# A change to a kernel

A Trainium2 kernel in raw Bass. Each change is traced through the code before it is run; then its result is given, and at the end why.

## The inputs

From the reference program:

~~~python
D_MODEL = 1024
BATCH = 1
SEQ = 1024
DEPTH = 1
MIX_WIDTH = D_MODEL
RET_WIDTH = MIX_WIDTH // 2
RET_HEADS = 4
RET_HEAD_DIM = RET_WIDTH // RET_HEADS
SB_WIDTH = MIX_WIDTH - RET_WIDTH
SB_HEADS = 8
SB_HEAD_DIM = SB_WIDTH // SB_HEADS
IN_PROJ_WIDTH = 4 * RET_WIDTH + 3 * SB_WIDTH
RET_CHUNK = 128
SB_BLOCK = 128
ROPE_BASE = 10000.0
N_EXPERTS = 32
TOP_K = 4
D_FF = D_MODEL
SWIGLU_LIMIT = 7.0
SWIGLU_ALPHA = 1.702
MOE_BLOCK = 128
EPS = 1e-6
kernel_name = "hymba_retention_stickbreaking_moe"
_drawn_inputs = setup_inputs
def setup_inputs(seed: int = 0) -> dict:
    key = jax.random.key(seed)
    ks = jax.random.split(key, 16)
    f32 = jnp.float32
    nrm = lambda k, shape, scale: jax.random.normal(k, shape, f32) * scale
    return {
        "x": nrm(ks[0], (BATCH, SEQ, D_MODEL), 1.0),
        "attn_norm_g": 1.0 + nrm(ks[1], (DEPTH, D_MODEL), 0.02),
        "w_in": nrm(ks[2], (DEPTH, D_MODEL, IN_PROJ_WIDTH), D_MODEL ** -0.5),
        "ret_norm_g": 1.0 + nrm(ks[3], (DEPTH, RET_HEADS, RET_HEAD_DIM), 0.02),
        "sb_q_norm_g": 1.0 + nrm(ks[4], (DEPTH, SB_HEAD_DIM), 0.02),
        "sb_k_norm_g": 1.0 + nrm(ks[5], (DEPTH, SB_HEAD_DIM), 0.02),
        "w_out": nrm(ks[6], (DEPTH, MIX_WIDTH, D_MODEL), MIX_WIDTH ** -0.5),
        "ffn_norm_g": 1.0 + nrm(ks[7], (DEPTH, D_MODEL), 0.02),
        "w_router": nrm(ks[8], (DEPTH, D_MODEL, N_EXPERTS), D_MODEL ** -0.5),
        "b_router": nrm(ks[9], (DEPTH, N_EXPERTS), 0.01),
        "w_gate_up": nrm(ks[10], (DEPTH, N_EXPERTS, D_MODEL, 2 * D_FF), D_MODEL ** -0.5),
        "b_gate_up": nrm(ks[11], (DEPTH, N_EXPERTS, 2 * D_FF), 0.02),
        "w_down": nrm(ks[12], (DEPTH, N_EXPERTS, D_FF, D_MODEL), D_FF ** -0.5),
        "b_down": nrm(ks[13], (DEPTH, N_EXPERTS, D_MODEL), 0.02),
    }
def setup_inputs(seed=0):
    import zlib
    import numpy as np
    out = dict(_drawn_inputs(seed))
    spreads = {}
    factors = {'sb_q_norm_g': 3.553,
     'sb_k_norm_g': 3.606,
     'b_gate_up': 5.857,
     'b_down': 6.631,
     'ret_norm_g': 3.289,
     'b_router': 3.039}
    for name, (base, spread) in spreads.items():
        noise = np.random.default_rng([zlib.crc32(name.encode()), seed]).standard_normal(out[name].shape)
        drawn = base * np.exp(spread * noise) if base else spread * noise
        out[name] = __import__('jax').numpy.asarray(drawn.astype(out[name].dtype))
    for name, factor in factors.items():
        out[name] = (out[name] * factor).astype(out[name].dtype)
    return out
~~~

## The kernel

This version passes the check below. Parts that the changes do not touch are left out, as marked.

~~~python
from contextlib import ExitStack
import numpy as np
import concourse.bass as bass
from concourse import mybir
F32 = mybir.dt.float32
U32 = mybir.dt.uint32
I32 = mybir.dt.int32
BF16 = mybir.dt.bfloat16
F32R = mybir.dt.float32r
ALU = mybir.AluOpType
ACT = mybir.ActivationFunctionType
X = mybir.AxisListType.X
P = 128
S = 1024
D = 1024
NT = S // P
KD = D // P
RH = 4
SH = 8
HD = 64
NIN = 3584
CH = 512
# ... lines 23 to 50 stand in the diff
    r, c = np.arange(P)[:, None], np.arange(P)[None, :]
    t[:, C_ID:C_ID + P] = r == c
    t[:, C_MB:C_MB + P] = np.where(r <= c, -BIG, 0.0)
    t[:, C_BO:C_BO + P] = (r // HD) == (c // HD)
# ... lines 55 to 61 stand in the diff
    t[:, C_TIL:C_TIL + NT] = np.arange(NT) * P
    gamma = 1.0 - 2.0 ** (-5.0 - np.arange(RH, dtype=np.float64))
    g = np.log(gamma)[None, None, :]
    t[:, C_GV:C_GV + NT * RH] = np.exp(-(tok[:, :, None] + 1) * g).reshape(P, -1)
# ... lines 66 to 74 left out
def layer(nc, x, attn_norm_g, w_in, ret_norm_g, sb_q_norm_g, sb_k_norm_g, w_out, ffn_norm_g,
          w_router, b_router, w_gate_up, b_gate_up, w_down, b_down, consts, rope, out):
    with ExitStack() as ctx:
# ... lines 78 to 81 left out
        def sem(name):
            return ctx.enter_context(nc.semaphore(name))
        with nc.sbuf_tensor("ring_r", [P, 24576], F32R) as ring_r, nc.sbuf_tensor("hx_r", [P, 8192], F32R) as hx_r, \
                nc.sbuf_tensor("mix_r", [P, 8192], F32R) as mix_r, nc.sbuf_tensor("work_r", [P, 9728], F32R) as work_r:
            pass
        ring = sb("ring", [P, 24576])
        hx = sb("hx", [P, 8192])
        mix = sb("mix", [P, 8192])
        work = sb("work", [P, 9728])
        cst = sb("cst", [P, C_N])
        small = sb("small", [P, 1154])
        bank = [ctx.enter_context(nc.psum_tensor(f"bank{i}", [P, 512], F32)) for i in range(8)]
        xn_dram = nc.dram_tensor("xn_scratch", [S, D], F32, kind="Internal").ap()
        ident = cst[:, C_ID:C_ID + P]
        mask_bias = cst[:, C_MB:C_MB + P]
        block_ones = cst[:, C_BO:C_BO + P]
# ... lines 98 to 104 stand in the diff
        g_v = cst[:, C_GV:C_GV + NT * RH].rearrange("p (i h) -> p i h", h=RH)
        further = cst[:, C_TH:C_TH + NB1]
        iota_x = cst[:, C_IX:C_IX + NX]
        g_o = cst[:, C_GO:C_GO + NT * RH].rearrange("p (i h) -> p i h", h=RH)
        def region(t, at, *shape):
            n = int(np.prod(shape))
            v = t[:, at:at + n]
            if len(shape) == 1:
                return v
            names = "abcd"[:len(shape)]
            return v.rearrange(f"p ({' '.join(names)}) -> p {' '.join(names)}",
                               **{k: s for k, s in zip(names, shape)})
# ... lines 117 to 158 left out
        vecs = small[:, 128:128 + V_N]
# ... lines 160 to 251 left out
        it_step = sem("it_step")
        l_pos = sem("l_pos")
        pool_go = sem("pool_go")
        bias_in = sem("bias_in")
        bias_tr = sem("bias_tr")
        bias_ok = sem("bias_ok")
        gu_in = [sem(f"gu_in{c}") for c in range(4)]
        dn_in = [sem(f"dn_in{c}") for c in range(2)]
        l_hot = sem("l_hot")
        l_id = sem("l_id")
        l_sum = sem("l_sum")
        l_keep = sem("l_keep")
        l_ok = sem("l_ok")
        g_in = sem("g_in")
        g_tr = sem("g_tr")
        g_xT = sem("g_xT")
        m_bias = sem("m_bias")
        m_gu = sem("m_gu")
        m_gate = sem("m_gate")
        m_up = sem("m_up")
        m_sig = sem("m_sig")
# ... lines 273 to 280 stand in the diff
        T_CHUNKS = (0, 1, 3, 4, 5)
        NSLAB = 2 * 7 * CH // SL
        groups = []
# ... lines 284 to 298 left out
        for p in range(SH // 2):
            for i in range(NT):
                for k0 in ((0,) if i < HT else (CH, 0)):
                    k1 = min(k0 + CH, (i + 1) * P)
                    for par in range(2):
                        units.append(dict(p=p, par=par, h=2 * p + par, i=i, k0=k0, n=(k1 - k0) // P, w=k1 - k0,
                                          at=D - (i + 1) * P + k0, row=(2 * (NT * p + i) + par) % 6,
# ... lines 306 to 321 left out
        def split_parts():
            def tile(i, k):
                at = (slice(None), slice(k, k + 4), slice(i * P, (i + 1) * P))
                return mixT[at], mix_hi[at], mix_lo[at]
            yield tile(0, 0)
            for nh in range(2):
                for k in range(KD):
                    at = (slice(None), k, slice(nh * CH, (nh + 1) * CH))
                    yield wo[at], wo_hi[at], wo_lo[at]
                    if nh == 0 and k == 0:
                        yield tile(0, 4)
            for i in range(1, NT):
# ... lines 334 to 383 stand in the diff
        gu_r = w_gate_up[0].rearrange("e (k p) (c n) -> e c p k n", p=P, n=512)
        dn_r = w_down[0].rearrange("e (k p) (c n) -> e c p k n", p=P, n=512)
        @block.sync
        def _(sp_eng):
            e = sp_eng
            def load_vectors():
                e.dma_start(vec_rows[V_AG:V_AG + 8], attn_norm_g[0].rearrange("(k p) -> k p", p=P)).then_inc(vec_in, 16)
                e.dma_start(vec_rows[V_FG:V_FG + 8], ffn_norm_g[0].rearrange("(k p) -> k p", p=P)).then_inc(vec_in, 16)
# ... lines 392 to 423 left out
            for c in range(2):
                e.dma_start(dn_ring[:, :, c * 512:(c + 1) * 512], dn_r[0, c]).then_inc(dn_in[c], 16)
# ... lines 426 to 432 left out
                e.dma_start(gu_ring[:, :, c * 512:(c + 1) * 512], gu_r[0, c]).then_inc(gu_in[c], 16)
            def load_expert(n, x_e):
                for c in range(4):
# ... lines 436 to 442 stand in the diff
            e.wait_ge(it_step, IT_STEPS)
            more = e.value_load(it_i[0:1, 1, NI - 1:NI], min_val=0, max_val=NX - 1)
            with e.If(more > 0):
                with e.Fori(NE, more + NE) as n:
                    load_expert(n, e.value_load(it_i[0:1, 0, bass.ds(n, 1)], min_val=0, max_val=NE - 1))
        @block.gpsimd
        def _(e):
            e.dma_start(brt, b_router.to_broadcast([P, NE])).then_inc(rt_in, 16)
            e.dma_start(wr, w_router[0].rearrange("(k p) n -> p k n", p=P)).then_inc(rt_in, 16)
            for th in range(2):
                for q in range(2 * RH):
                    dst = (rqT if q < RH else rkT)[:, q % RH, :]
                    e.wait_ge(prj_free, NG // 2 * th + q + 1)
                    e.tensor_tensor(dst, dst, prj_tmp[:, q % 2], ALU.add).then_inc(rope_ok, 1)
                for c in range(HT * th, HT * (th + 1)):
# ... lines 458 to 460 left out
                    e.tensor_tensor(ob, ob, rs.unsqueeze(2).to_broadcast([P, RH, P]), ALU.mult).then_inc(r_norm, 1)
            e.wait_ge(r_mix, NT)
            e.wait_ge(prj_free, NG)
            e.memset(dv[0:1, 0], 0.0).then_inc(z_zero, 1)
            e.wait_ge(z_zero, 1)
            for i in range(NT):
# ... lines 467 to 511 stand in the diff
            def square(i):
                e.wait_ge(xt_in[i % HT], 16 * (i // HT + 1))
                if i:
# ... lines 515 to 518 left out
            def upper_slab(j):
                e.wait_ge(win_in[j % 2], 16 * (j // 2 + 1))
                e.activation(w_hi[j % 2], w_raw[j % 2], ACT.Copy).then_inc(ws_hi, 1)
            def upper_tokens(th):
# ... lines 523 to 525 left out
                for k in range(0, KD, 2):
                    e.activation(x_hi[:, k:k + 2], x_raw[:, k:k + 2], ACT.Copy).then_inc(xs_hi, 1)
# ... lines 528 to 590 left out
            def remains(n):
# ... lines 592 to 595 left out
                e.activation(stick[:, n % 4, 0:w], bank[n % 4][:, 0:w], ACT.Sigmoid, scale=-1.0).then_inc(z_not, 1)
            def pair_up(p, j):
                if p >= 2:
                    e.wait_ge(z_ok, PAIR * (p - 1))
                src, upper = ((sqT, q_hi), (skT, k_hi))[j]
                e.activation(upper[p % 2], src[:, p, :], ACT.Copy).then_inc(z_up, 1)
# ... lines 602 to 624 left out
            for raw, upper, _lower in split_parts():
                e.activation(upper, raw, ACT.Copy).then_inc(es_hi, 1)
            for i in range(NT):
# ... lines 628 to 639 left out
                e.activation(xn2[:, i % 2], x2[:, i % 2], ACT.Copy, scale=rstd2[:, i:i + 1]).then_inc(e_norm, 1)
            e.wait_ge(f_step, 1)
            e.activation(f_w, f_w, ACT.Exp).then_inc(f_exp, 1)
# ... lines 643 to 671 stand in the diff
                e.wait_ge(a_norm, i + 1)
                for hf in range(2):
                    m = 2 * i + hf
# ... lines 675 to 683 left out
            e.transpose(bank[3][:, 0:V_N], vec_rows, cst[0:V_N, C_ID:C_ID + V_N]).then_inc(vec_tr, 1)
            def project(g):
# ... lines 686 to 690 left out
                for k in range(KD):
                    if g in (0, NG // 2) and k % 2 == 0:
                        e.wait_ge(xs_lo, 4 * u["th"] + k // 2 + 1)
                    for xs, ws in ((x_hi, w_hi), (x_lo, w_hi), (x_hi, w_lo)):
                        if u["c"] in T_CHUNKS:
                            dst, lhs, rhs = bank[g % 3][:, :], ws[b][:, k, u["s"] * P:(u["s"] + 1) * P], xs[:, k, :]
                        else:
                            dst, lhs, rhs = bank[g % 3][:, 0:SL], xs[:, k, u["s"] * P:(u["s"] + 1) * P], ws[b][:, k, :]
# ... lines 699 to 706 left out
            def retention(th, t):
# ... lines 708 to 715 left out
                if c is not None:
# ... lines 717 to 730 left out
                    for h in range(RH):
                        mm = e.matmul(bank[7][:, h * P:(h + 1) * P], k_tok[:, c % 2, h * P:(h + 1) * P],
                                      rv[:, i, h * P:(h + 1) * P], start=c == 0 and h == 0, stop=True,
                                      skip_group_check=True)
# ... lines 735 to 829 left out
            def out_proj(i):
                for nh in range(2):
# ... lines 832 to 834 left out
                    for k in range(KD):
                        if i == 0:
                            e.wait_ge(es_lo, 10 + k + 1 if nh else (2 if k == 0 else k + 3))
                        elif nh == 0 and k == 0:
                            e.wait_ge(es_lo, 18 + 2 * i)
                        tokens, cols = slice(i * P, (i + 1) * P), slice(nh * CH, (nh + 1) * CH)
# ... lines 841 to 870 left out
            e.matmul(bank[2][:, 0:NT * NE], before_b, f_m.rearrange("p i e -> p (i e)"), start=True, stop=False,
                     skip_group_check=True)
            for j in range(NT - 1):
                n = NT - 1 - j
                mm = e.matmul(bank[2][:, (j + 1) * NE:NT * NE].rearrange("p (i e) -> p i e", e=NE), ones_b,
                              f_m[:, j:j + 1, :].to_broadcast([P, n, NE]), start=False, stop=j == NT - 2,
                              skip_group_check=True)
            for j in range(NT):
# ... lines 879 to 923 stand in the diff
                    e.wait_ge(m_up, n * 8 + (f + 1))
                    for part in range(2):
                        for k in range(KD):
                            mm = e.matmul(bank[f % 2][:, part * CAP:part * CAP + w],
# ... lines 928 to 971 stand in the diff
                        choose(widths[:half])
                    with e.Else():
                        choose(widths[half:])
                choose(WIDTHS)
            e.wait_ge(it_step, 1)
            with e.Fori(0, NE) as n:
                block_pe(n)
            more = e.value_load(it_i[0:1, 1, NI - 1:NI], min_val=0, max_val=NX - 1)
# ... lines 980 to 986 stand in the diff
                e.wait_ge(a_sq, i + 1)
                e.tensor_scalar(ms[:, i:i + 1], ssq[:, i:i + 1], 1.0 / D, EPS, ALU.mult, ALU.add).then_inc(a_ms, 1)
                e.wait_ge(a_root, i + 1)
# ... lines 990 to 993 left out
                e.tensor_scalar(x_norm[i % 2], x_in[i % HT], rstd[:, i:i + 1], None, ALU.mult).then_inc(a_norm, 1)
            def to_raw(i):
                if i >= HT:
                    e.wait_ge(xs_lo, KD // 2)
                for hf in range(2):
                    e.wait_ge(a_tr, 2 * i + hf + 1)
                    g = vecs[:, V_AG + 4 * hf:V_AG + 4 * hf + 4]
                    e.tensor_tensor(x_raw[:, 4 * hf:4 * hf + 4, (i % HT) * P:(i % HT + 1) * P],
                                    bank[4 + (2 * i + hf) % 4][:, :].rearrange("p (k t) -> p k t", t=P),
                                    g.unsqueeze(2).to_broadcast([P, 4, P]), ALU.mult).then_inc(a_hx, 1)
            def lower_slab(j):
                e.wait_ge(ws_hi, j + 1)
                e.tensor_tensor(w_lo[j % 2], w_raw[j % 2], w_hi[j % 2].bitcast(F32), ALU.subtract).then_inc(ws_lo, 1)
            def lower_tokens(th):
                for q in range(KD // 2):
                    e.wait_ge(xs_hi, KD // 2 * th + q + 1)
                    e.tensor_tensor(x_lo[:, 2 * q:2 * q + 2], x_raw[:, 2 * q:2 * q + 2],
                                    x_hi[:, 2 * q:2 * q + 2].bitcast(F32), ALU.subtract).then_inc(xs_lo, 1)
# ... lines 1012 to 1014 left out
            e.tensor_copy(vecs, bank[3][:, 0:V_N]).then_inc(vec_ok, 1)
            e.wait_ge(vec_ok, 1)
            e.tensor_scalar(sbq_g, vecs[:, V_SQ:V_SQ + 1], HD ** -0.5, None, ALU.mult).then_inc(vec_ok, 1)
# ... lines 1018 to 1023 left out
            def qk_norm(q):
                u = groups[QK[q]]
                c, th = u["c"], u["th"]
                dst = (sqT if c == 4 else skT)[:, u["row"], th * CH:(th + 1) * CH]
                gv = sbq_g if c == 4 else vecs[:, V_SK:V_SK + 1]
                e.wait_ge(qk_inv, q + 1)
                e.scalar_tensor_tensor(dst, bank[QK[q] % 3][:, :], gv, prj_std, ALU.mult, ALU.mult).then_inc(prj_free, 1)
# ... lines 1031 to 1187 left out
            def split(upto):
                for raw, upper, lower in list(split_parts())[done[0]:upto]:
                    done[0] += 1
                    e.wait_ge(es_hi, done[0])
                    e.tensor_tensor(lower, raw, upper.bitcast(F32), ALU.subtract).then_inc(es_lo, 1)
# ... lines 1193 to 1231 left out
            def list_hot(n, x_e):
                e.tensor_scalar(pos_s, pos[:, :, bass.ds(x_e, 1)].rearrange("p i o -> p (i o)"), it_base[:, bass.ds(n, 1)],
                                None, ALU.subtract).then_inc(l_pos, 1)
                e.scalar_tensor_tensor(tw_s[:, :, 2:5], pos[:, :, bass.ds(x_e, 1)].to_broadcast([P, NT, 3]),
# ... lines 1236 to 1254 stand in the diff
                ins.then_inc(it_step, 1)
                e.wait_ge(it_step, built[0])
            e.tensor_copy(f_cnt, bank[3][:, 0:NE])
            e.tensor_copy(tw_s[:, :, 0], tile_at)
            e.tensor_copy(tw_s[:, :, 1], tok_id[:, 0:1].to_broadcast([P, NT]))
            e.memset(it_base, 0.0)
            e.memset(it_low, 0.0)
            table(e.tensor_copy(it_i[:, 1, 0:NE], bank[3][:, 0:NE]))
# ... lines 1263 to 1284 stand in the diff
                                  further.unsqueeze(1).to_broadcast([P, NE, NB1]), ALU.is_gt))
            table(e.tensor_reduce(f_over, few, X, ALU.add))
            table(e.tensor_tensor_scan(f_cum, ones[:, 0:NE], f_over, 0.0, ALU.mult, ALU.add))
            table(e.tensor_tensor(f_x, f_cum.unsqueeze(1).to_broadcast(grid), iota_x.unsqueeze(2).to_broadcast(grid),
# ... lines 1289 to 1299 left out
            table(e.tensor_tensor(it_f[:, 1, NE:NI], f_prior, it_base[:, NE:NI], ALU.subtract))
            table(e.tensor_copy(it_f[:, 1, NI - 1:NI], f_cum[:, NE - 1:NE]))
            table(e.tensor_copy(it_f[:, 0, 0:NE], iota_e))
# ... lines 1303 to 1310 stand in the diff
                    b = f % 2
                    e.wait_ge(m_gu, n * 8 + (f + 1))
                    e.wait_ge(m_hid, n * 8 + (f + 1))
                    e.tensor_scalar(g1[:, b], bank[b][:, 0:CAP], be[:, f:f + 1], GLIM, ALU.add, ALU.min)\
# ... lines 1315 to 1320 stand in the diff
                    e.wait_ge(m_gs, n * 8 + (f + 3))
                    e.scalar_tensor_tensor(hid[:, f, :], u1[:, b], 1.0 - GLIM, gs[:, b], ALU.max, ALU.mult)\
                        .then_inc(m_hid, 1)
# ... lines 1324 to 1347 stand in the diff
            with e.If(more > 0):
                with e.Fori(NE, more + NE) as n:
                    block_dve(n, e.value_load(it_i[0:1, 0, bass.ds(n, 1)], min_val=0, max_val=NE - 1))
# ... lines 1351 to 1363 left out
~~~

## The check

Each version is built for the chip and then run in the instruction-level simulator with its race detector on. The run must end, and the outputs must be finite and agree with the reference within bounds. A version can fail by a data race, a semaphore race, a deadlock, NaN or inf, wrong values, a read of memory that it has not written, or a refusal by the build. The simulator fills memory that was never written with NaN and refuses most reads of bytes that still belong to an earlier tile.

## Change 1, to the kernel above

~~~diff
--- before.py
+++ after.py
@@ -23,28 +23,33 @@
 SL = 256
 HT = NT // 2
 NE = 32
-CAP = 168
-HC = CAP // 2
+OV = 32
+GR = P // OV
+RO = 2
+CAP = P + RO * OV
+NH = 1 + RO
 TOPK = 4
 NB1 = -(-S // CAP) - 1
 NX = TOPK * S // CAP + 1
 NI = NE + NX
-WIDTHS = (140, CAP)
+WIDTHS = (140, 168, CAP)
 IT_STEPS = 18
 EPS = 1e-6
 BIG = 1.0e30
 GLIM = 7.0
 GALPHA = 1.702
-C_ID, C_MB, C_BO, C_LS, C_ON, C_CA = (P * i for i in range(6))
+C_ID, C_ON, C_MB, C_BO, C_LS, C_CA = (P * i for i in range(6))
 C_IO = 6 * P
-C_I32 = C_IO + CAP
+C_I32 = C_IO + NH * P
 C_TID = C_I32 + NE
 C_TIL = C_TID + NT
 C_GV = C_TIL + NT
 C_GO = C_GV + NT * RH
 C_TH = C_GO + NT * RH
 C_IX = C_TH + NB1
-C_N = C_IX + NX
+C_SEL = C_IX + NX
+C_J = C_SEL + NE + 1
+C_N = C_J + 1
 V_AG, V_FG, V_RG, V_SQ, V_SK, V_N = 0, 8, 16, 20, 21, 22
 def constants():
     t = np.zeros((P, C_N), np.float32)
@@ -55,7 +60,9 @@
     t[:, C_LS:C_LS + P] = r < c
     t[:, C_ON:C_ON + P] = 1.0
     t[:, C_CA:C_CA + P] = r <= c
-    t[:, C_IO:C_IO + CAP] = np.arange(CAP)
+    t[:, C_IO:C_IO + NH * P] = np.concatenate([np.arange(P)] + [P + OV * j + np.arange(P) % OV for j in range(RO)])
+    t[:, C_SEL:C_SEL + NE + 1] = r % NE == np.arange(NE + 1)[None, :]
+    t[:, C_J] = np.arange(P) // OV
     t[:, C_I32:C_I32 + NE] = np.arange(NE)
     tok = np.arange(NT)[None, :] * P + np.arange(P)[:, None]
     t[:, C_TID:C_TID + NT] = tok
@@ -98,7 +105,9 @@
         before = cst[:, C_LS:C_LS + P]
         ones = cst[:, C_ON:C_ON + P]
         causal = cst[:, C_CA:C_CA + P]
-        iota_cap = cst[:, C_IO:C_IO + CAP]
+        slot_at = cst[:, C_IO:C_IO + NH * P]
+        expert_rows = cst[0:3 * NE, C_SEL:C_SEL + NE + 1]
+        quarter = cst[:, C_J:C_J + 1]
         iota_e = cst[:, C_I32:C_I32 + NE]
         tok_id = cst[:, C_TID:C_TID + NT]
         tile_at = cst[:, C_TIL:C_TIL + NT]
@@ -273,8 +282,13 @@
         m_gs = sem("m_gs")
         m_hid = sem("m_hid")
         m_dn = sem("m_dn")
-        m_y = sem("m_y")
-        m_ytr = sem("m_ytr")
+        s_sel = sem("s_sel")
+        h_hi = sem("h_hi")
+        h_lo = sem("h_lo")
+        c_hi = sem("c_hi")
+        c_lo = sem("c_lo")
+        b_cast = sem("b_cast")
+        b_sub = sem("b_sub")
         m_yo = sem("m_yo")
         sc_done = sem("sc_done")
         block = ctx.enter_context(nc.Block())
@@ -334,50 +348,59 @@
                 for k in (0, 4):
                     yield tile(i, k)
         hid = region(hx, 0, KD, CAP)
-        xT = region(hx, 1344, KD, CAP)
-        yT = region(hx, 2688, KD, CAP)
-        hot = region(hx[:, 4032:4032 + NT * CAP // 2].bitcast(BF16), 0, NT, CAP)
-        g1 = region(hx, 5376, 2, CAP)
-        u1 = region(hx, 5712, 2, CAP)
-        sg = region(hx, 6048, 2, CAP)
-        gs = region(hx, 6384, 2, CAP)
-        be = region(hx, 6720, 24)
-        l_raw = region(hx, 6744, 2)[0:HC]
-        idx = hx[0:HC, 6760:6762].bitcast(U32)
-        wsel = hx[0:HC, 6762:6764]
-        idx_sc = hx[0:HC, 6764:6766].bitcast(U32)
-        w_sc = hx[0:HC, 6766:6768]
-        btab = region(hx, 6784, NE, 24)
-        pos_s = region(hx, 6768, NT)
-        tw_s = region(hx[:, 7552:7552 + NT * 5 // 2].bitcast(BF16), 0, NT, 5)
-        xg = region(mix, 0, 2, D)[0:HC]
-        yo = region(mix, 2048, 2, D)[0:HC]
-        pos = region(mix, 4096, NT, NE + 1)
-        twx = region(mix[:, 4360:4360 + NT * (NE + 1) * 3 // 2].bitcast(BF16), 0, NT, NE + 1, 3)
+        hid_lo = region(hx_r, 0, KD, CAP)[:, :, 0:P]
+        hid_hi = region(hx_r, 1536, KD, P)
+        xT = region(hx, 2560, KD, CAP)
+        g1 = region(hx, 4096, 2, CAP)
+        u1 = region(hx, 4480, 2, CAP)
+        sg = region(hx, 4864, 2, CAP)
+        gs = region(hx, 5248, 2, CAP)
+        xg = region(hx, 5632, D)
+        xg_o = region(hx, 6656, RO, 2 * P)
+        y_m = region(hx, 5632, D)
+        y_o = region(hx, 6656, RO, 2 * P)
+        pos = region(hx, 7168, NT, NE + 1)
+        twx = region(hx[:, 7432:7432 + NT * (NE + 1) * 3 // 2].bitcast(BF16), 0, NT, NE + 1, 3)
+        tw_s = region(hx[:, 7828:7828 + NT * 5 // 2].bitcast(BF16), 0, NT, 5)
+        pos_s = region(hx, 7848, NT)
+        it_base = region(hx, 7856, NI)
+        it_low = region(hx, 7856 + NI, NI)
+        it_f = region(hx, 7856 + 2 * NI, 2, NI)
+        it_i = region(hx, 7856 + 4 * NI, 2, NI).bitcast(I32)
+        btab = region(small, 224, NE, 16)
+        be = region(small, 736, 16)
+        l_raw = region(small, 752, NH)
+        idx = small[:, 756:756 + NH].bitcast(U32)
+        wsel = small[:, 760:760 + NH]
+        idx_sc = small[:, 764:764 + NH].bitcast(U32)
+        w_sc = small[:, 768:768 + NH]
+        sel = small[:, 776:840].bitcast(BF16)[0:3 * NE]
+        bias_d = cst[:, C_MB:C_MB + D // 2].bitcast(BF16)[0:3 * NE]
+        hot = region(work[:, 8192:9728].bitcast(BF16), 0, NT, NH * P)
         f_a = region(work[:, 9216:9728].bitcast(BF16), 0, NT, 4, NE)
         f_b = region(work, 0, NT, 4, NE)
-        f_n = region(work, 8192, NT, NE)
-        f_r = region(work, 8448, NT, NE)
-        f_c = region(work, 8704, NT, NE)
+        f_t = region(work, 1024, NT, NE)
+        f_n = region(work, 1280, NT, NE)
+        f_r = region(work, 1536, NT, NE)
+        f_c = region(work, 1792, NT, NE)
         f_w = region(work, 8960, NT, 4)
         f_s = region(work, 8992, NT)
-        f_t = region(work, 1024, NT, NE)
-        f_over = region(work, 9064, NE)
-        f_cum = region(work, 9096, NE)
-        f_cnt = region(work, 9128, NE)
-        f_prior = region(work, 9160, NX)
+        f_cnt = region(work, 768, NE)
+        f_over = region(work, 800, NE)
+        f_cum = region(work, 832, NE)
+        f_prior = region(work, 864, NX)
         f_x = region(work, 0, NX, NE)
         f_y = region(work, 1024, NX, NE)
-        it_base = region(mix, 5024, NI)
-        it_low = region(mix, 5088, NI)
-        it_f = region(mix, 5152, 2, NI)
-        it_i = region(mix, 5280, 2, NI).bitcast(I32)
-        b_rows = region(work, 4096, 3072)[0:NE]
+        b_rows = region(work, 4096, 2048)[0:NE]
+        b_raw = region(work, 6144, D)[0:3 * NE]
+        dn_hi, dn_lo = region(work_r, 0, 2, KD, CH), region(mix_r, 0, 2, KD, CH)
         gu_ring = region(ring, 0, KD, 2048)
         dn_ring = region(ring, 16384, KD, D)
         xr = x[0].rearrange("(i p) d -> i p d", p=P)
         outr = out[0].rearrange("(i p) d -> i p d", p=P)
         out_rows = out[0]
+        out_quarters = out[0].rearrange("t (j n) -> (t j) n", j=GR)
+        xn_quarters = xn_dram.rearrange("t (j n) -> (t j) n", j=GR)
         xnr = xn_dram.rearrange("(i p) d -> i p d", p=P)
         win_r = w_in[0].rearrange("(k p) (c n) -> c p k n", p=P, n=SL)
         rope_r = rope.rearrange("p (a h n) -> h p a n", a=2, h=2)
@@ -436,7 +459,7 @@
                     e.wait_ge(m_gu, n * 8 + (2 * c - 6))
                     e.dma_start(gu_ring[:, :, c * 512:(c + 1) * 512], gu_r[x_e, c]).then_inc(gu_in[c], 16)
                 for c in range(2):
-                    e.wait_ge(m_dn, n * 8 + (4 * c - 4))
+                    e.wait_ge(m_dn, n * 2 + 2)
                     e.dma_start(dn_ring[:, :, c * 512:(c + 1) * 512], dn_r[x_e, c]).then_inc(dn_in[c], 16)
             with e.Fori(1, NE) as n:
                 load_expert(n, n)
@@ -467,45 +490,49 @@
                 e.wait_ge(z_shift[i // HT], 48)
                 e.tensor_tensor(dv[:, i], sv[:, i], dv[:, i], ALU.subtract).then_inc(z_dv, 1)
             def gather():
-                for h in range(2):
-                    e.indirect_dma_start(out=xg[:, h], out_offset=None, in_=xn_dram,
-                                         in_offset=bass.IndirectOffsetOnAxis(ap=idx[:, h:h + 1], axis=0)).then_inc(g_in, 16)
+                e.indirect_dma_start(out=xg, out_offset=None, in_=xn_dram,
+                                     in_offset=bass.IndirectOffsetOnAxis(ap=idx[:, 0:1], axis=0)).then_inc(g_in, 16)
+                for r in range(RO):
+                    e.indirect_dma_start(out=xg_o[:, r], out_offset=None, in_=xn_quarters,
+                                         in_offset=bass.IndirectOffsetOnAxis(ap=idx[:, 1 + r:2 + r], axis=0)).then_inc(g_in, 16)
             e.wait_ge(e_log, NT)
             e.wait_ge(e_st[0], 128)
             e.wait_ge(e_st[1], 128)
-            e.dma_start(b_rows[:, 2048:3072], b_down[0]).then_inc(sc_done, 16)
+            for g in range(3):
+                e.dma_start(b_raw[g * NE:(g + 1) * NE], b_down[0]).then_inc(sc_done, 16)
             e.wait_ge(l_ok, 1)
             e.wait_ge(e_st[0], 128)
             e.wait_ge(e_st[1], 128)
             e.wait_ge(e_prj, 16)
             gather()
             def add_rows(n):
-                e.wait_ge(sc_done, n * 32 + 16)
-                e.wait_ge(m_yo, n * 4 + 4)
+                e.wait_ge(l_keep, n + 1)
+                e.wait_ge(m_yo, n * 4 + 8)
                 e.sem_inc(pool_go, 1)
-                for h in range(2):
-                    e.indirect_dma_start(out=out_rows, in_=yo[:, h], in_offset=None, compute_op=ALU.add,
-                                         out_offset=bass.IndirectOffsetOnAxis(ap=idx_sc[:, h:h + 1], axis=0)).then_inc(sc_done, 16)
+                e.indirect_dma_start(out=out_rows, in_=y_m, in_offset=None, compute_op=ALU.add,
+                                     out_offset=bass.IndirectOffsetOnAxis(ap=idx_sc[:, 0:1], axis=0)).then_inc(sc_done, 16)
+                for r in range(RO):
+                    e.indirect_dma_start(out=out_quarters, in_=y_o[:, r], in_offset=None, compute_op=ALU.add,
+                                         out_offset=bass.IndirectOffsetOnAxis(ap=idx_sc[:, 1 + r:2 + r], axis=0))\
+                        .then_inc(sc_done, 16)
             def block_dmas(n):
-                add_rows(n)
                 e.wait_ge(l_ok, n + 2)
-                e.wait_ge(g_tr, n * 3 + 3)
+                e.wait_ge(sc_done, n * 48 + 48)
                 e.sem_inc(pool_go, 1)
                 gather()
+                add_rows(n)
             with e.Fori(0, NE) as n:
                 block_dmas(n)
-            e.wait_ge(sc_done, 32 * NE + 16)
-            e.wait_ge(g_in, 32 * (NE + 1))
+            e.wait_ge(sc_done, 48 * NE + 48)
+            e.wait_ge(g_in, 48 * (NE + 1))
             e.wait_ge(it_step, IT_STEPS)
             more = e.value_load(it_i[0:1, 1, NI - 1:NI], min_val=0, max_val=NX - 1)
             with e.If(more > 0):
                 with e.Fori(NE, more + NE) as n:
                     block_dmas(n)
-                    e.wait_ge(sc_done, n * 32 + 48)
-                    e.wait_ge(g_in, n * 32 + 64)
+                    e.wait_ge(sc_done, n * 48 + 96)
+                    e.wait_ge(g_in, n * 48 + 96)
                     e.sem_inc(pool_go, 1)
-            add_rows(more + NE)
-            e.wait_ge(sc_done, more * 32 + (NE * 32 + 48))
         @block.scalar
         def _(e):
             e.dma_start(cst[:, :], consts).then_inc(const_in, 16)
@@ -643,29 +670,47 @@
             e.wait_ge(e_log, NT)
             e.wait_ge(e_st[0], 128)
             e.wait_ge(e_st[1], 128)
-            e.dma_start(b_rows[:, 0:2048], b_gate_up[0]).then_inc(bias_in, 16)
+            e.dma_start(b_rows, b_gate_up[0]).then_inc(bias_in, 16)
+            e.wait_ge(sc_done, 48)
+            e.activation(bias_d, b_raw, ACT.Copy).then_inc(b_cast, 1)
+            for g in range(1, 3):
+                e.wait_ge(b_sub, g)
+                for h in range(g, 3):
+                    rows = slice(h * NE, (h + 1) * NE)
+                    cp = e.activation(bias_d[rows], b_raw[rows], ACT.Copy)
+                cp.then_inc(b_cast, 1)
+            def upper(n, q):
+                nh, k = q // 4, q % 4 * 2
+                if k == 0:
+                    e.wait_ge(dn_in[nh], n * 16 + 16)
+                e.activation(dn_hi[:, nh, k:k + 2], dn_ring[:, k:k + 2, nh * CH:(nh + 1) * CH], ACT.Copy).then_inc(c_hi, 1)
             def weigh_rows(n):
-                e.wait_ge(sc_done, n * 32 + 16)
-                for h in range(2):
-                    for q in range(2):
-                        m = 2 * h + q
-                        e.wait_ge(m_ytr, n * 4 + (m + 1))
-                        e.activation(yo[:, h, q * 512:(q + 1) * 512], bank[4 + m][0:HC, :], ACT.Copy,
-                                     scale=w_sc[:, h:h + 1]).then_inc(m_yo, 1)
+                e.wait_ge(l_keep, n + 1)
+                e.wait_ge(g_tr, n * 4 + 8)
+                for t in range(2):
+                    e.wait_ge(m_dn, n * 2 + (t + 3))
+                    e.activation(y_m[:, t * CH:(t + 1) * CH], bank[2 + t][:, :], ACT.Copy, scale=w_sc[:, 0:1]).then_inc(m_yo, 1)
+                for r in range(RO):
+                    e.activation(y_o[:, r], bank[7][:, r * 2 * P:(r + 1) * 2 * P], ACT.Copy,
+                                 scale=w_sc[:, 1 + r:2 + r]).then_inc(m_yo, 1)
             def block_act(n):
                 for f in range(KD):
                     e.wait_ge(m_gate, n * 8 + (f + 1))
                     e.wait_ge(m_gs, n * 8 + (f + 1))
                     e.activation(sg[:, f % 2], g1[:, f % 2], ACT.Sigmoid, scale=GALPHA).then_inc(m_sig, 1)
-                    if f == 0:
-                        weigh_rows(n)
+                    if 3 <= f < 7:
+                        upper(n, 2 * f - 6)
+                        upper(n, 2 * f - 5)
+                    e.wait_ge(m_hid, n * 8 + (f + 3))
+                    e.activation(hid_hi[:, f], hid[:, f, 0:P], ACT.Copy).then_inc(h_hi, 1)
+                weigh_rows(n)
+            e.wait_ge(it_step, IT_STEPS)
             with e.Fori(0, NE) as n:
                 block_act(n)
             more = e.value_load(it_i[0:1, 1, NI - 1:NI], min_val=0, max_val=NX - 1)
             with e.If(more > 0):
                 with e.Fori(NE, more + NE) as n:
                     block_act(n)
-            weigh_rows(more + NE)
         @block.tensor
         def _(e):
             def turn_tile(i):
@@ -879,45 +924,59 @@
                 mm = e.matmul(bank[3][:, 0:NE], ones_b, f_m[:, j, :], start=j == 0, stop=j == NT - 1)
             mm.then_inc(f_rank, 1)
             def token_list():
-                for h in range(2):
+                for h in range(NH):
                     for i in range(NT):
-                        mm = e.matmul(bank[7][0:HC, 5 * h:5 * h + 5], hot[:, i, h * HC:(h + 1) * HC], tw_s[:, i, :],
+                        mm = e.matmul(bank[7][:, 5 * h:5 * h + 5], hot[:, i, h * P:(h + 1) * P], tw_s[:, i, :],
                                       start=i == 0, stop=i == NT - 1)
                 mm.then_inc(l_sum, 1)
             def turn_tokens():
-                for k in range(KD):
-                    for h in range(2):
-                        at = (k % 3) * CAP + h * HC
-                        mm = e.transpose(bank[4 + k // 3][:, at:at + HC], xg[:, h, k * P:(k + 1) * P],
-                                         cst[0:HC, C_ID:C_ID + HC])
-                    if k in (2, 5, 7):
-                        mm.then_inc(g_tr, 1)
+                for m in range(2):
+                    for q in range(4):
+                        mm = e.transpose(bank[4 + m][:, q * P:(q + 1) * P], xg[:, (4 * m + q) * P:(4 * m + q + 1) * P], ident)
+                    mm.then_inc(g_tr, 1)
+                for r in range(RO):
+                    for c in range(2):
+                        mm = e.transpose(bank[6][:, (2 * r + c) * P:(2 * r + c + 1) * P], xg_o[:, r, c * P:(c + 1) * P], ident)
+                    mm.then_inc(g_tr, 1)
             e.wait_ge(l_hot, 1)
             token_list()
             e.wait_ge(bias_in, 16)
-            e.wait_ge(sc_done, 16)
             e.wait_ge(e_x2, 16)
-            for j in range(24):
-                if j < 16:
-                    src = b_rows[:, (j % 8) * 256 + j // 8:(j % 8) * 256 + 256:2]
-                else:
-                    src = b_rows[:, 2048 + (j - 16) * P:2048 + (j - 15) * P]
-                mm = e.transpose(bank[j // 12][:, (j % 12) * NE:(j % 12 + 1) * NE], src, cst[0:NE, C_ID:C_ID + NE])
+            for j in range(16):
+                mm = e.transpose(bank[j // 8][:, (j % 8) * NE:(j % 8 + 1) * NE],
+                                 b_rows[:, (j % 8) * 256 + j // 8:(j % 8) * 256 + 256:2], cst[0:NE, C_ID:C_ID + NE])
             mm.then_inc(bias_tr, 1)
             e.wait_ge(bias_ok, 3)
-            e.wait_ge(g_in, 32)
+            e.wait_ge(g_in, 48)
             turn_tokens()
-            def turn_rows(n):
-                e.wait_ge(m_y, n * 8 + 2)
-                e.wait_ge(l_ok, n + 1)
-                for h in range(2):
-                    for q in range(2):
-                        for r in range(4):
-                            mm = e.transpose(bank[4 + 2 * h + q][0:HC, r * P:(r + 1) * P],
-                                             yT[:, 4 * q + r, h * HC:(h + 1) * HC], ident)
-                        mm.then_inc(m_ytr, 1)
-            def block_matmuls(n, w):
-                e.wait_ge(g_xT, n * 3 + 3)
+            def quarter_rows(j):
+                return slice(j * OV, (j + 1) * OV)
+            def down_bias(t):
+                e.matmul(bank[2 + t][:, :], sel, bias_d[:, t * CH:(t + 1) * CH], start=True, stop=False,
+                         skip_group_check=True)
+            def over_bias():
+                for r in range(RO):
+                    for j in range(GR):
+                        e.matmul(bank[7][quarter_rows(j), r * 2 * P:(r + 1) * 2 * P], sel[:, 0:OV],
+                                 bias_d[:, j * 2 * P:(j + 1) * 2 * P], start=True, stop=False, skip_group_check=True)
+            def down_main(n, t, k):
+                if t == 0:
+                    e.wait_ge(h_lo, n * 8 + (k + 1))
+                if k % 2 == 0:
+                    e.wait_ge(c_lo, n * 8 + (4 * t + k // 2 + 1))
+                for h, w in ((hid_hi, dn_hi), (hid_lo, dn_hi), (hid_hi, dn_lo)):
+                    mm = e.matmul(bank[2 + t][:, :], h[:, k], w[:, t, k], start=False, stop=k == KD - 1 and w is dn_lo,
+                                  skip_group_check=True)
+                if k == KD - 1:
+                    mm.then_inc(m_dn, 1)
+            def down_over(r):
+                for k in range(KD):
+                    for j in range(GR):
+                        e.matmul(bank[7][quarter_rows(j), r * 2 * P:(r + 1) * 2 * P],
+                                 hid[:, k, P + r * OV:P + (r + 1) * OV], dn_ring[:, k, j * 2 * P:(j + 1) * 2 * P],
+                                 start=False, stop=k == KD - 1, skip_group_check=True)
+            def block_matmuls(n, w, tokens):
+                e.wait_ge(g_xT, n * 4 + 4)
                 for f in range(KD):
                     if f % 2 == 0:
                         e.wait_ge(gu_in[f // 2], n * 16 + 16)
@@ -928,44 +987,34 @@
                                           gu_ring[:, k, f * 256 + part:(f + 1) * 256:2], xT[:, k, 0:w],
                                           start=k == 0, stop=k == KD - 1)
                     mm.then_inc(m_gu, 1)
-                    if f == 0:
-                        turn_rows(n)
                     if f == 5:
                         e.wait_ge(l_hot, n + 2)
                         e.wait_ge(m_yo, n * 4 + 4)
                         token_list()
-                def down(j, k):
-                    return e.matmul(bank[2 + j % 2][:, 0:w], dn_ring[:, k, j * P:(j + 1) * P], hid[:, k, 0:w],
-                                    start=k == 0, stop=k == KD - 1)
-                e.wait_ge(dn_in[0], n * 16 + 16)
-                e.wait_ge(m_hid, n * 8 + 9)
-                e.wait_ge(m_y, n * 8 + 1)
-                for k in range(KD - 1):
-                    down(0, k)
-                e.wait_ge(m_y, n * 8 + 2)
-                for k in range(KD // 2):
-                    down(1, k)
-                e.wait_ge(m_hid, n * 8 + 10)
-                down(0, KD - 1).then_inc(m_dn, 1)
-                for k in range(KD // 2, KD):
-                    mm = down(1, k)
-                mm.then_inc(m_dn, 1)
-                for j in range(2, KD):
-                    if j == 4:
-                        e.wait_ge(dn_in[1], n * 16 + 16)
-                    e.wait_ge(m_y, n * 8 + (j + 1))
-                    for k in range(KD):
-                        mm = down(j, k)
-                    mm.then_inc(m_dn, 1)
-                    if j == 5:
-                        e.wait_ge(g_in, n * 32 + 64)
-                        e.wait_ge(m_yo, n * 4 + 4)
-                        turn_tokens()
+                e.wait_ge(s_sel, n + 1)
+                down_bias(0)
+                for k in range(KD):
+                    down_main(n, 0, k)
+                down_bias(1)
+                for k in range(4):
+                    down_main(n, 1, k)
+                e.wait_ge(g_in, n * 48 + 96)
+                turn_tokens()
+                for k in range(4, KD - 1):
+                    down_main(n, 1, k)
+                e.wait_ge(l_ok, n + 2)
+                over_bias()
+                with e.If(tokens > P):
+                    down_over(0)
+                if w > P + OV:
+                    with e.If(tokens > P + OV):
+                        down_over(1)
+                down_main(n, 1, KD - 1)
             def block_pe(n):
                 tokens = e.value_load(it_i[0:1, 1, bass.ds(n, 1)], min_val=-S, max_val=S)
                 def choose(widths):
                     if len(widths) == 1:
-                        block_matmuls(n, widths[0])
+                        block_matmuls(n, widths[0], tokens)
                         return
                     half = len(widths) // 2
                     with e.If(tokens <= widths[half - 1]):
@@ -980,7 +1029,6 @@
             with e.If(more > 0):
                 with e.Fori(NE, more + NE) as n:
                     block_pe(n)
-            turn_rows(more + NE)
         @block.vector
         def _(e):
             def normalise(i):
@@ -1236,19 +1284,26 @@
                                        it_low[:, bass.ds(n, 1)],
                                        twx[:, :, bass.ds(x_e, 1), :].rearrange("p i o c -> p i (o c)"), ALU.is_ge, ALU.mult)
                 e.wait_ge(l_pos, n + 1)
-                e.tensor_tensor(hot, pos_s.unsqueeze(2).to_broadcast([P, NT, CAP]),
-                                iota_cap.unsqueeze(1).to_broadcast([P, NT, CAP]), ALU.is_equal).then_inc(l_hot, 1)
+                e.tensor_tensor(hot, pos_s.unsqueeze(2).to_broadcast([P, NT, NH * P]),
+                                slot_at.unsqueeze(1).to_broadcast([P, NT, NH * P]), ALU.is_equal).then_inc(l_hot, 1)
             def list_out(n):
-                sums = bank[7][0:HC, 0:10].rearrange("p (h c) -> p h c", c=5)
+                sums = bank[7][:, 0:5 * NH].rearrange("p (h c) -> p h c", c=5)
                 e.tensor_reduce(l_raw, sums[:, :, 0:2], X, ALU.add).then_inc(l_id, 1)
                 e.tensor_reduce(wsel, sums[:, :, 2:5], X, ALU.add)
                 e.wait_ge(l_id, n + 1)
-                e.tensor_copy(idx, l_raw).then_inc(l_ok, 1)
+                e.tensor_copy(idx[:, 0:1], l_raw[:, 0:1])
+                e.tensor_scalar(idx[:, 1:NH], l_raw[:, 1:NH], float(GR), quarter, ALU.mult, ALU.add).then_inc(l_ok, 1)
             def tokens_out(m):
-                n = 3 if m < 2 else 2
-                g = vecs[:, V_FG + 3 * m:V_FG + 3 * m + n]
-                e.tensor_tensor(xT[:, 3 * m:3 * m + n, :], bank[4 + m][:, 0:n * CAP].rearrange("p (k t) -> p k t", t=CAP),
-                                g.unsqueeze(2).to_broadcast([P, n, CAP]), ALU.mult).then_inc(g_xT, 1)
+                if m < 2:
+                    g = vecs[:, V_FG + 4 * m:V_FG + 4 * m + 4]
+                    e.tensor_tensor(xT[:, 4 * m:4 * m + 4, 0:P], bank[4 + m][:, :].rearrange("p (k t) -> p k t", t=P),
+                                    g.unsqueeze(2).to_broadcast([P, 4, P]), ALU.mult).then_inc(g_xT, 1)
+                else:
+                    r = m - 2
+                    g = vecs[:, V_FG:V_FG + KD].rearrange("p (j c) -> p c j", c=2)
+                    dst = xT[:, :, P + r * OV:P + (r + 1) * OV].rearrange("p (j c) t -> p c j t", c=2)
+                    e.tensor_tensor(dst, bank[6][:, r * 2 * P:(r + 1) * 2 * P].rearrange("p (c j t) -> p c j t", c=2, j=GR),
+                                    g.unsqueeze(3).to_broadcast([P, 2, GR, OV]), ALU.mult).then_inc(g_xT, 1)
             built = [0]
             def table(ins):
                 built[0] += 1
@@ -1263,22 +1318,24 @@
             list_hot(0, 0)
             e.wait_ge(l_sum, 1)
             list_out(0)
-            e.wait_ge(l_ok, 1)
-            e.tensor_copy(idx_sc, idx)
-            e.memset(w_sc, 0.0)
-            e.memset(yT, 0.0).then_inc(m_y, 2)
+            e.memset(hid, 0.0)
             e.wait_ge(bias_tr, 1)
             for m in range(2):
-                e.tensor_copy(btab[:, :, 12 * m:12 * m + 12],
-                              bank[m][:, 0:12 * NE].rearrange("p (j e) -> p e j", e=NE)).then_inc(bias_ok, 1)
+                e.tensor_copy(btab[:, :, 8 * m:8 * m + 8],
+                              bank[m][:, 0:8 * NE].rearrange("p (j e) -> p e j", e=NE)).then_inc(bias_ok, 1)
             e.wait_ge(bias_ok, 2)
             e.tensor_scalar(btab[:, :, 8:16], btab[:, :, 8:16], 1.0, None, ALU.add).then_inc(bias_ok, 1)
             e.wait_ge(bias_ok, 3)
-            for m in range(3):
+            for g in range(1, 3):
+                e.wait_ge(b_cast, g)
+                rows = slice(0, 3 * NE) if g == 1 else slice(2 * NE, 3 * NE)
+                e.tensor_tensor(b_raw[rows], b_raw[rows], bias_d[rows], ALU.subtract).then_inc(b_sub, 1)
+            for m in range(4):
                 e.wait_ge(g_tr, m + 1)
                 tokens_out(m)
-            for s_ in (m_up, m_gs, m_hid):
+            for s_ in (m_up, m_gs, m_hid, m_dn):
                 e.sem_inc(s_, 2)
+            e.sem_inc(m_yo, 4)
             grid = [P, NX, NE]
             few = region(work, 0, NE, NB1)
             table(e.tensor_tensor(few, f_cnt.unsqueeze(2).to_broadcast([P, NE, NB1]),
@@ -1303,8 +1360,17 @@
             e.tensor_copy(it_i[:, 0, :], it_f[:, 0, :])
             table(e.tensor_copy(it_i[:, 1, NE:NI], it_f[:, 1, NE:NI]))
             assert built[0] == IT_STEPS
+            def lower(n, q):
+                nh, k = q // 4, q % 4 * 2
+                e.wait_ge(c_hi, n * 8 + (q + 1))
+                e.tensor_tensor(dn_lo[:, nh, k:k + 2], dn_ring[:, k:k + 2, nh * CH:(nh + 1) * CH],
+                                dn_hi[:, nh, k:k + 2].bitcast(F32), ALU.subtract).then_inc(c_lo, 1)
+            def hidden_low(n, f):
+                e.wait_ge(h_hi, n * 8 + (f + 1))
+                e.tensor_tensor(hid_lo[:, f], hid[:, f, 0:P], hid_hi[:, f].bitcast(F32), ALU.subtract).then_inc(h_lo, 1)
             def block_dve(n, x_e):
-                e.wait_ge(m_y, n * 8 + 2)
+                e.wait_ge(m_dn, n * 2 + 2)
+                e.tensor_copy(sel, expert_rows[:, bass.ds(x_e, 1)].to_broadcast([3 * NE, P])).then_inc(s_sel, 1)
                 e.tensor_copy(be, btab[:, bass.ds(x_e, 1), :].rearrange("p o j -> p (o j)")).then_inc(m_bias, 1)
                 e.wait_ge(m_bias, n + 1)
                 for f in range(KD):
@@ -1315,6 +1381,8 @@
                         .then_inc(m_gate, 1)
                     e.tensor_scalar(u1[:, b], bank[b][:, CAP:2 * CAP], be[:, 8 + f:9 + f], GLIM + 1.0,
                                     ALU.add, ALU.min).then_inc(m_up, 1)
+                    if f:
+                        hidden_low(n, f - 1)
                     e.wait_ge(m_sig, n * 8 + (f + 1))
                     e.wait_ge(m_up, n * 8 + (f + 3))
                     e.tensor_tensor(gs[:, b], g1[:, b], sg[:, b], ALU.mult).then_inc(m_gs, 1)
@@ -1324,24 +1392,22 @@
                     if f == 2:
                         e.wait_ge(l_sum, n + 1)
                         list_hot(n + 1, e.value_load(it_i[0:1, 0, bass.ds(n + 1, 1)], min_val=0, max_val=NE))
+                    if 3 <= f < 7:
+                        lower(n, 2 * f - 6)
+                        lower(n, 2 * f - 5)
                     if f == 6:
                         e.wait_ge(l_ok, n + 1)
                         e.wait_ge(m_yo, n * 4 + 4)
-                        e.wait_ge(sc_done, n * 32 + 48)
+                        e.wait_ge(sc_done, n * 48 + 48)
                         e.tensor_copy(idx_sc, idx)
                         e.tensor_copy(w_sc, wsel).then_inc(l_keep, 1)
                         e.wait_ge(l_keep, n + 1)
                         e.wait_ge(l_sum, n + 2)
                         list_out(n + 1)
-                e.wait_ge(m_ytr, n * 4 + 4)
-                for j in range(KD):
-                    e.wait_ge(m_dn, n * 8 + (j + 1))
-                    e.tensor_scalar(yT[:, j, :], bank[2 + j % 2][:, 0:CAP], be[:, 16 + j:17 + j], None, ALU.add)\
-                        .then_inc(m_y, 1)
-                    if j == 6:
-                        for m in range(3):
-                            e.wait_ge(g_tr, n * 3 + (m + 4))
-                            tokens_out(m)
+                hidden_low(n, KD - 1)
+                for m in range(4):
+                    e.wait_ge(g_tr, n * 4 + (m + 5))
+                    tokens_out(m)
             with e.Fori(0, NE) as n:
                 block_dve(n, n)
             more = e.value_load(it_i[0:1, 1, NI - 1:NI], min_val=0, max_val=NX - 1)
~~~

### Trace

1. The diff in order.
 - Constants: CAP 168→192, with OV=32, GR=4, RO=2, NH=3. NB1=5, NX=22, NI=54, WIDTHS=(140,168,192). C_ON moves, and slot, selector and quarter columns are added.
 - Views: `slot_at`, `expert_rows`, `quarter`.
 - Semaphores: m_y and m_ytr go. s_sel, h_hi/h_lo, c_hi/c_lo, b_cast and b_sub come.
 - Regions: hx, small, work and mix are laid out again. `y_m` aliases `xg`, `hid_lo` aliases `hid`, and `bias_d` lies over constants.
 - Sync: dn loads wait on m_dn n*2+2.
 - Pool: three gathers and three scatters per block (48 each), gather first.
 - ACT: bias casts, `upper`, hid_hi, `weigh_rows` from banks 2, 3 and 7.
 - PE: `token_list` in thirds, `turn_tokens` in banks 4 to 6, bias matmuls, split down projection in banks 2 and 3, overflow in bank 7.
 - DVE: `tokens_out` ×4, bias residuals, `lower`, `hidden_low`, sel. The yT drain is removed.

2. Space in hx: hid 0–1536, hid_hi –2560, xT –4096, g1/u1/sg/gs 384 each –5632, xg –6656, xg_o –7168, pos 264 –7432, twx 396 –7828, tw_s 20 –7848, pos_s –7856, tables 6·54=324 –8180, which is ≤ 8192. In small: btab 224–736, be –752, lists –771, sel 776–840. hot is 8·384 bf16 = 1536 words, 8192–9728. dn_hi and dn_lo take 8192 words each. No newly printed region overruns its tensor. What hx, mix and small held earlier is partly in left-out lines.

3. Does dn_hi overwrite tables in work? f_cnt to f_prior sit at 768–886, and f_x is 704 words. ACT has `e.wait_ge(it_step, IT_STEPS)` before its loop, so the builds are finished. `bias_d` covers columns 256–768 (MB, BO, LS, CA). `ones` moved to 128–256 and survives, and the identity is at 0–128. Later readers of the covered four are attention and ranking. The cast stands after `e_log` NT, and the rank matmul reads `before_b`, whose writer is not printed.

4. Bias splitting: ACT casts 96 rows (b_cast 1), DVE subtracts all (b_sub 1), ACT recasts groups 1 and 2 (b_cast 2), DVE subtracts group 2, ACT casts group 2. The groups hold high, middle and low parts, and `sel` is one-hot in all three, so their sum is b_down. Is the last cast ordered before PE? PE at f=7 waits m_up ≥ 8, which with the seed of 2 means the f=5 `u1`. DVE passed m_sig 5 before that, and ACT issued that sigmoid after the cast in its strict FIFO queue. This order holds.

5. Aliased xg/y_m. Block 0: gather(1) waits l_ok 2 and sc_done 48. ACT writes y_m only after g_tr 8, all four marks of that gather's transposes. Scatter waits m_yo 8 (seed 4 plus 4). Block 1's gather waits sc_done 96, so the three scatters have landed. idx_sc is rewritten at f=6 after sc_done n*48+48 and m_yo n*4+4. At n=31 these are 1536 and 128, matching 48+31·48 and 4+31·4.

6. Weights. sync for n=1 waits m_dn 4, the seed plus both of block 0's marks. The second mark is on the last `down_main(n, 1, KD - 1)`, behind the overflow matmuls, and MATMULs complete in program order. ACT's `upper` waits dn_in, so dn_hi reuse follows too. c_hi counts 8 per block and `lower` waits each. PE waits c_lo n*8+1…8.

7. Deadlock? Block 0: DVE at f=6 needs l_sum 2. PE gives it at f=5, needing l_hot 2 (DVE f=2) and m_yo 4 (the seed). PE at `g_in` 96 needs gather(1), which needs l_ok 2 from that f=6. The hid_hi copy needs m_hid f+3, and ACT's earlier sigmoid f already lets DVE reach it. ACT's `weigh_rows` waits l_keep n+1, g_tr n*4+8 and m_dn n*2+3 and +4, none of which needs ACT again. No cycle appears. The removed m_y waits guarded yT, banks 2/3 and, at the head of `block_dve`, the rewrite of `be`. Now block n+1's `down_bias` waits s_sel n+2, and DVE orders that only after m_dn. Is ACT's read of banks 2/3 over? PE passed `m_yo` (n+1)*4+4 at f=5, which closes it.

8. Overflow shapes. Gather row = 4·token + p//32, 256 wide. Transposing chunk c gives k=2j+c at columns (j,t), and `tokens_out` places them so. Outputs in bank 7 start at partitions 0/32/64/96, legal column tiles, with N=256. w=140 covers 128–159 only as far as tokens ≤ 140, and 168 and 192 use the last third if tokens > 160. Unused slots carry weight 0.

9. `turn_tokens` marks g_tr after r=0, while r=1 then writes columns 256–511 of the same bank 6. DVE's `tokens_out(2)` waits only n*4+7 and reads columns 0–255. Is there an order between that read and the r=1 transposes? None is printed. The Trainium skill's PSUM page makes a TensorE write against a VectorE read of one bank × quadrant a collision even at disjoint columns. DVE first does two 512-element passes while PE runs a few transposes, so an overlap depends on timing. This stays a possible bank conflict.

10. Bank 7 bits. `over_bias` runs `for r in range(RO)`, `for j in range(GR)`, every matmul with `start=True`. For r=0 it writes bias in columns 0–255 of quadrants 0 to 3 and sets their bits. For r=1, j=0, start=True writes columns 256–511 of quadrant 0. The skill's PSUM page says the first-matmul flag clears the bits of the whole 2 KiB bank over the quadrants written, without touching data. After r=1 the bits of columns 0–255 are therefore clear in all four quadrants, with bias data still standing.

11. `down_over(0)` then begins with k=0, `start=False`, in columns 0–255. Bits are clear, so it overwrites and the bias is lost; k=1…7 accumulate. `down_over(1)` finds its own bits set and keeps its bias. `skip_group_check=True` silences any group complaint. Does other code suggest narrower clearing? Retention uses `start=c==0 and h==0` for four column ranges of bank 7, which is the pattern bank-wide clearing demands. `token_list` closes each group before the next start, so it is unharmed.

12. Reach and size. Mean load is 1024·4/32 = 128 tokens per expert, so a good part of the experts exceed P and run `down_over(0)`. Their slots 128–159 lose b_down, whose deviation is 0.02·6.631 ≈ 0.13, scaled by a router weight near a quarter: about 0.03 per element on hundreds of token contributions, far above rounding. Experts with ≤128 tokens do not run it. The bound itself is not printed.

13. Weighing: the lost bias follows on every schedule once an expert has more than 128 tokens. The bank 6 overlap depends on timing or on how strictly banks are judged, and would be reported earlier if it is flagged. The forecast is finite but wrong values from the cleared bits of bank 7, with the bank conflict as the main alternative.

Verdict before the run: it gives wrong values (chance of passing: 14 in 100).

### Result

The version failed with a data race.

~~~text
PsumBankConflict: PSUM bank conflict (core 0): DVE READ(bank6) and the earlier PE WRITE(bank6) both use PSUM bank 6, partitions 0-31, and nothing orders them: the earlier instruction is PE instruction #3505 and engine DVE is only synchronized with PE instructions through #3503.
Prior Instruction I-6131 :  PE Matmult out=[dt.float32@bank6_set+384:[[512, 128], [1, 128]]] in=[dt.float32@cst_set:[[1325, 128], [1, 128]], dt.float32@hx_set+7040:[[8192, 128], [1, 128]]] start_tensor_calc=True stop_tensor_calc=True is_transpose=True tile_size=(128, 128) tile_position=(0, 0)  update:S[g_tr]++1
Current Instruction I-9436 : DVE TensorTensor wait:S[g_tr]>=3 out=[dt.float32@hx_set+2688:[[8192, 128], [192, 2], [384, 4], [1, 32]]] in=[dt.float32@bank6_set:[[512, 128], [1, 256]], dt.float32@small_set+136:[[1154, 128], [1, 2], [2, 4], [0, 32]]] op=AluOpType.mult  update:S[g_xT]++1
~~~

## Trying a fix

Step 9: DVE's `g_tr` ≥ 3 covers PE through #3503; #3505 writes bank 6 at +384. Marking only the last transpose, by 2, keeps both passes in bank 6 and every count. Steps 10 and 11's bank 7 loss needs start only at r=0.

~~~diff
--- before.py
+++ after.py
@@ -938,5 +938,5 @@
                     for c in range(2):
                         mm = e.transpose(bank[6][:, (2 * r + c) * P:(2 * r + c + 1) * P], xg_o[:, r, c * P:(c + 1) * P], ident)
-                    mm.then_inc(g_tr, 1)
+                mm.then_inc(g_tr, 2)
             e.wait_ge(l_hot, 1)
             token_list()
@@ -959,5 +959,5 @@
                     for j in range(GR):
                         e.matmul(bank[7][quarter_rows(j), r * 2 * P:(r + 1) * 2 * P], sel[:, 0:OV],
-                                 bias_d[:, j * 2 * P:(j + 1) * 2 * P], start=True, stop=False, skip_group_check=True)
+                                 bias_d[:, j * 2 * P:(j + 1) * 2 * P], start=r == 0, stop=True, skip_group_check=True)
             def down_main(n, t, k):
                 if t == 0:
~~~

Both `tokens_out` passes over bank 6 now follow all four of its transposes, and `g_tr` still rises by four per block. In bank 7 the r=0 starts clear each quadrant once, so r=1 writes its bias onto clear bits and `down_over` adds to both. The first failure came before the block loop, so a race or a value fault in it could still show. The counts traced through that loop agree, which makes a pass likely. Chance of passing: 77 in 100.

The patched version passed the check.

The run confirms that the order over bank 6 closes the race; the patched version was not run on a chip. The moved mark cures that fault. It gives up the overlap of `tokens_out(2)` with the r=1 transposes, as any cure within one bank must. The bank 7 hunk mends the cleared bits by the page's rule, but no run tested it alone, nor its `stop=True`. The printed code shows no further place to mend.

## Why change 1 failed

A read on another engine and a TensorE write in the same bank × quadrant need an order between them, disjoint columns included. Either the read waits for the write, or the write is held until the read is done. Here neither was so: the r=0 mark lets the read of bank 6 start, and nothing holds the r=1 transposes back. The Trainium skill's PSUM page reports a TensorE write with a VectorE read there as a hardware error with wrong read data. A chip is harmed whenever the two overlap in time; whether they would here is not run.

Before the change `if k in (2, 5, 7)` put one mark on the last transpose of each of banks 4, 5 and 6, so no marked bank was written again before its read.

The trace in hindsight. Step 9 found the pair at the loop's wait (`n*4+7`), did not name the prologue's wait that the message reports, and left it as "a possible bank conflict" because "an overlap depends on timing". Step 13 ranked it below the lost bias on that ground. What was assumed is that a late DVE makes the pair less than certain. The printed `e.wait_ge(g_tr, m + 1)` against two `mm.then_inc(g_tr, 1)` in one bank leaves the pair unordered on every schedule. A race detector reports that, and in the prologue, before any `down_over` runs.

Steps 10 and 11 name a second fault by the PSUM page's bank-wide clearing, and the patched version mends it together with the first. The failing run stopped before that code. Step 13's forecast of finite but wrong values was wrong about how this version fails, since the check ended it with the data race. Step 12 had no bound to measure the lost bias against. On the chip the page predicts the loss (not run).

To carry over. When a change packs two separately marked groups of TensorE writes into one PSUM bank and quadrant, check that a read of the first group on another engine waits for the last write of the second group, or that the second group waits for that read. Disjoint columns and likely timing do not order the pair.
